# A change to a kernel

A Trainium2 kernel in raw Bass. Each change is traced through the code before it is run; then its result is given, and at the end why.

## The inputs

From the reference program:

~~~python
D_MODEL = 1024
BATCH = 1
SEQ = 256
DEPTH = 2
HEAD_DIM = 64
Q_BLOCK = 128
NSA_HEADS = 8
NSA_KV_HEADS = 2
CMP_LEN = 32
CMP_STRIDE = 16
CMP_HIDDEN = 256
SLC_LEN = 64
SLC_TOPN = 16
NSA_WINDOW = 512
FORCE_SCORE = 1e4
SB_HEADS = 4
SWA_HEADS = 4
SWA_KV_HEADS = 2
SWA_WINDOW = 128
NUM_BUCKETS = 32
MAX_DISTANCE = 128
N_BIAS_HEADS = NSA_HEADS + SWA_HEADS
D_FF = 2816
NORM_EPS = 1e-6
NEG_INF = -1e30
N_BRANCHES = 3
SPLIT_SIZES = (
    NSA_HEADS * HEAD_DIM,
    NSA_KV_HEADS * HEAD_DIM, NSA_KV_HEADS * HEAD_DIM,
    NSA_KV_HEADS * HEAD_DIM, NSA_KV_HEADS * HEAD_DIM,
    NSA_KV_HEADS * HEAD_DIM, NSA_KV_HEADS * HEAD_DIM,
    3 * NSA_HEADS,
    SB_HEADS * HEAD_DIM, SB_HEADS * HEAD_DIM, SB_HEADS * HEAD_DIM,
    SWA_HEADS * HEAD_DIM, SWA_KV_HEADS * HEAD_DIM, SWA_KV_HEADS * HEAD_DIM,
    N_BRANCHES * D_MODEL,
)
D_IN = sum(SPLIT_SIZES)
SPLIT_POINTS = tuple(int(p) for p in np.cumsum(SPLIT_SIZES)[:-1])
CHUNK = 64
N_MEM = 256
D_MIX = D_MODEL
def setup_inputs(seed=0):
    out = dict(first_inputs(seed))
    for name, value in second_inputs(seed + 1).items():
        if name != "x":
            out[name + "_2"] = value
    return out
def setup_inputs(seed=0):
    import zlib
    import numpy as np
    out = dict(_drawn_inputs(seed))
    spreads = {}
    factors = {'nsa_q_norm': 5.378,
     'nsa_k_norm': 4.363,
     'swa_q_norm': 8.0,
     'swa_k_norm': 3.403,
     'swa_sinks': 3.377,
     'gla_norm_g_2': 8.0,
     'b_s_2': 3.865,
     'sgu_ln_g_2': 5.336,
     'sgu_ln_b_2': 6.545,
     'b_router_2': 3.273}
    for name, (base, spread) in spreads.items():
        noise = np.random.default_rng([zlib.crc32(name.encode()), seed]).standard_normal(out[name].shape)
        drawn = base * np.exp(spread * noise) if base else spread * noise
        out[name] = __import__('jax').numpy.asarray(drawn.astype(out[name].dtype))
    for name, factor in factors.items():
        out[name] = (out[name] * factor).astype(out[name].dtype)
    return out
~~~

## The kernel

This version passes the check below. Parts that the changes do not touch are left out, as marked.

~~~python
import math
from contextlib import ExitStack, contextmanager
import numpy as np
import concourse.bass as bass
from concourse import mybir
F32 = mybir.dt.float32
F32R = mybir.dt.float32r
ALU = mybir.AluOpType
ACT = mybir.ActivationFunctionType
AX = mybir.AxisListType
P = 128
S = 256
T = S // P
D = 1024
K = D // P
L = 2
F = 2816
FP = F // 256
FR = F // 256
HD = 64
D_IN = 5656
W1 = 202
N1 = D_IN // W1
D_IN2 = 2576
W2 = 184
N2 = D_IN2 // W2
SLOTS = 4
SLOT = 2048
NE = 16
DE = 512
NG_ = 4
EG = NE // NG_
NCMP = 15
# ... lines 34 to 36 left out
ALPHA = (2.0 * L) ** 0.25
# ... lines 38 to 41 left out
V_F1, V_MIX, V_F2, V_POS, V_QN, V_KN, V_WQN, V_WKN, V_GN, V_BS = 0, 8, 16, 24, 40, 41, 42, 43, 44, 48
VL = 52
(O_ID, O_MB, O_MS, O_MC, O_MCN, O_SB, O_SBN, O_U, O_ONE, O_REV, O_CHO, O_FLIP, O_NTH) = (
    0, 128, 384, 640, 670, 700, 1084, 1468, 1596, 1724, 1852, 1854, 1982)
CONW = 2110
DVE1, DVE2 = 103, 115
NLOAD = 1 + L * (3 + 1 + 8 + 2) + 5
UNITS = [(2, 0, 0), (2, 0, 1)] + [(k, g, t) for k in range(2) for g in range(2) for t in range(T)]
NU = len(UNITS)
def both(u):
    return sum(t for _, _, t in UNITS[:u])
class Ring:
    def __init__(self):
        self.v, self.n = 0, 0
    def next(self):
        self.n += 1
        return (self.n - 1) % SLOTS
    def full(self):
        return self.v * (16 // SLOTS) + 16 * ((self.n - 1) // SLOTS + 1)
    def done(self):
        return self.v + SLOTS + self.n
class Count:
    def __init__(self):
        self.v, self.n = 0, 0
class Steps:
    def __init__(self, eng, sem):
        self.eng, self.sem, self.v, self.n = eng, sem, 0, 0
    def link(self, ins):
        ins.then_inc(self.sem, 1)
        self.n += 1
        self.eng.wait_ge(self.sem, self.v + self.n)
def wait_apart(eng, sem, value, held, least):
    value = eng.compute_val(value)
    eng.wait_ge(held, least)
    eng.wait_ge(sem, value)
@contextmanager
def loop(eng, count, *counters):
    before = [(c.v, c.n) for c, _ in counters]
    with eng.Fori(0, count) as i:
        for (c, per), (v, n) in zip(counters, before):
            c.v = v + i * per
        yield i
        for (c, per), (v, n) in zip(counters, before):
            assert c.n - n == per, f"a turn has {c.n - n} steps, not {per}"
    for (c, per), (v, n) in zip(counters, before):
        c.v, c.n = v, n + count * per
def build(nc, a, out, con, hot_rev, hot, scratch):
    ctx = ExitStack()
    with ctx:
        def sb(name, shape, dtype=F32):
            return ctx.enter_context(nc.sbuf_tensor(name, shape, dtype))[:]
        def over(name, shape, at):
            return nc.alloc_sbuf_tensor_at(name, shape, F32R, offset=at).ap()
        def sem(name):
            return ctx.enter_context(nc.semaphore(name))
        CON = sb("CON", [P, CONW])
        IDENT = CON[:, O_ID:O_ID + P]
        X = sb("X", [P, T, D])
        TMP = sb("TMP", [P, T, D])
        HTH = sb("HTH", [P, K, S], F32R)
        HTL = sb("HTL", [P, K, S], F32R)
        at_ring = nc.sbuf_base
        RINGS = sb("RINGS", [P, SLOTS, SLOT])
        at_proj = nc.sbuf_base
        PROJ = sb("PROJ", [P, T, D_IN])
        TT = sb("TT", [P, 20, S])
        QKN = sb("QKN", [P, T, 18, HD])
        KD = sb("KD", [P, T, 5, 2, 2, HD])
        BIAS = sb("BIAS", [P, 12, S])
        BIASC = sb("BIASC", [P, 16, NCMP])
        at_pr = nc.sbuf_base
        PR = sb("PR", [P, 2, 4, S])
        PT = sb("PT", [P, 2, 2, 512])
        Y = sb("Y", [P, T, D])
        LV = sb("LV", [P, VL + 2])
        VECT = sb("VECT", [P, L * VL])
        VEC = sb("VEC", [L * VL, P])
        HS = sb("HS", [64, 2, 256])
        HST = sb("HST", [P, 2, 64])
        HSTV = sb("HSTV", [P, 2, 4, 32])
        KCN = sb("KCN", [64, 2, HD])
        KCT = sb("KCT", [P, 64])
        VCB = sb("VCB", [P, 4, HD])
        PC = sb("PC", [P, 16, 32])
        SMALL = sb("SMALL", [P, 512])
        SINK = sb("SINK", [P, L, 4])
        NEGH = sb("NEGH", [P, 64])
        WAB = sb("WAB", [17, S])
        AT = sb("AT", [32, S])
        BR = sb("BR", [P, NE])
        GATE = sb("GATE", [P, NE, T])
        GCUR = sb("GCUR", [P, 4])
        GSEAT = sb("GSEAT", [P, NE])
        CROWDED = ctx.enter_context(nc.sbuf_tensor("CROWDED", [P, 1], mybir.dt.int32))[:]
        COEF = sb("COEF", [P, 2, 4])
        SINKL = sb("SINKL", [P, 4])
        YD = sb("YD", [P, 256])
        RTN = sb("RTN", [P, 8])
        RTC = sb("RTC", [P, 128])
        RB = sb("RB", [32, 12])
        RBP = sb("RBP", [32, 3, 2, 2])
        def flat(x):
            return x.rearrange("p t n -> p (t n)")
        SEAT = flat(PROJ)[:, 0:1024].rearrange("p (g t n) -> p g t n", g=NG_, t=T)
        SEATT = flat(TMP)[:, 0:1024].rearrange("p (g t n) -> p g t n", g=NG_, t=T)
        XSEAT = flat(TMP)[:, 1024:2048].rearrange("p (k n) -> p k n", n=P)
        YSEAT = flat(PROJ)[:, 1024:1024 + NG_ * D]
        PROJ2 = flat(PROJ)[:, 0:T * D_IN2].rearrange("p (t n) -> p t n", t=T)
        RH = over("RH", [P, 2, SLOT], at_pr)
        RL = over("RL", [P, SLOTS, SLOT], at_ring)
        GH, GL = (over(n, [P, 22, S], at_proj + 4 * i * 22 * S) for i, n in enumerate(("GH", "GL")))
        MEMH, MEML = (over(n, [P, K, S], at_proj + 4 * (T * D_IN2 + i * K * S)) for i, n in enumerate(("MEMH", "MEML")))
        EHH, EHL = (over(n, [P, 4, S], at_proj + 4 * (T * D_IN2 + 2 * K * S + i * 4 * S)) for i, n in enumerate(("EHH", "EHL")))
        HT, GT, MEMT, EH = (HTH, HTL), (GH, GL), (MEMH, MEML), (EHH, EHL)
        BTF = flat(KD.rearrange("p t a b c d -> p t (a b c d)"))[:, 0:2048]
        BT = BTF.rearrange("p (a r n) -> p a r n", a=2, r=16)
        HOTR = flat(PROJ)[0:32, 0:512]
        HOT = flat(PROJ)[0:32, 512:1024]
        VBIAS = flat(PROJ)[0:12, 1024:1536]
        BFLIP = flat(PROJ)[:, 2048:2048 + 12 * S].rearrange("p (h n) -> p h n", h=12)
        SIL = flat(Y)[:, 0:1024].rearrange("p (a n) -> p a n", a=2)
        HIDDEN = flat(Y)[:, 1024:2048].rearrange("p (a k n) -> p a k n", a=2, k=2)
        EX = flat(TMP)[:, 0:1536].rearrange("p (h n) -> p h n", h=4)
        GX = PR.rearrange("p u h n -> p (u h n)")[:, 0:1024].rearrange("p (h n) -> p h n", h=4)
        ZS = PR.rearrange("p u h n -> p (u h n)")[:, 0:1536].rearrange("p (h n) -> p h n", h=4)
        LNGB = flat(BIAS)[:, 0:2 * D].rearrange("p (g n) -> p g n", g=2)
        SGB = flat(BIAS)[:, 2 * D:2 * D + 1024].rearrange("p (g n) -> p g n", g=2)
        STATE = BTF[:, 0:1280].rearrange("p (c h v) -> p c h v", c=5, h=2)
        WST = BTF[:, 1280:1792].rearrange("p (g t) -> p g t", g=4)
        VX = flat(PROJ)[:, 0:2048].rearrange("p (t n) -> p t n", t=2)
        PXT = flat(PROJ)[:, 2048:4096].rearrange("p (b h n) -> p b h n", b=2, h=4)
        KDEC = QKN[:, :, 0:4, :].rearrange("p t h d -> p t (h d)")
        KEXP = QKN[:, :, 4:8, :].rearrange("p t h d -> p t (h d)")
        OH = SMALL[:, 476:484].rearrange("p (t g) -> p t g", t=T)
        def spread(ap, at, n):
            return bass.AP(tensor=ap.tensor, offset=ap.offset, ap=[*ap.ap[:at], [0, n], *ap.ap[at:]])
        PS = ctx.enter_context(nc.psum_tensor("PS", [P, 8, 512], F32))[:]
        ring_full = [sem(f"ring_full{i}") for i in range(SLOTS)]
        chunks_done = sem("chunks_done")
        consts_loaded = sem("consts_loaded")
        x_loaded = sem("x_loaded")
        mem_loaded = sem("mem_loaded")
        bias_row = sem("bias_row")
        rb_ready = sem("rb_ready")
# ... lines 186 to 199 left out
        ht_h = sem("ht_h")
        ht_l = sem("ht_l")
# ... lines 202 to 238 left out
        o_taken = sem("o_taken")
# ... lines 240 to 304 left out
        def tr1(l, k):
            return l * 5 + k
        def tr2(l, k):
            return 1 + 5 * L + l * 4 + k
        def st1(l, k):
            return l * 3 + k
        def st2(l, k):
            return 3 * L + l * 3 + k
        x_view = a["x"][0].rearrange("(t p) n -> p t n", p=P)
        out_view = out[0].rearrange("(t p) n -> p t n", p=P)
        block = ctx.enter_context(nc.Block())
        @block.sync
        def _(sp):
            ring = Ring()
            def load(src, shape_fn):
                slot = ring.next()
                sp.wait_ge(chunks_done, ring.v + ring.n)
                sp.dma_start(shape_fn(RINGS[:, slot, :]), src).then_inc(ring_full[slot], 16)
            def cols(w, l, c0, n):
                src = w[l].rearrange("(k p) n -> p k n", p=P)[:, :, bass.ds(c0, n)]
                load(src, lambda r: r[:, 0:src.shape[1] * n].rearrange("p (k n) -> p k n", n=n))
            def rows(w, l, r0, n=D):
                src = w[l, bass.ds(r0, 2 * P), :].rearrange("(k p) n -> p k n", p=P)
                load(src, lambda r: r[:, 0:2 * n].rearrange("p (k n) -> p k n", n=n))
# ... lines 329 to 340 left out
            def swiglu(l, n):
                def pair(j):
                    cols(a[n + "_w_gate"], l, j * 256, 256)
                    cols(a[n + "_w_up"], l, j * 256, 256)
                many(FP, pair, 2)
                many(FR, lambda j: rows(a[n + "_w_down"], l, j * 256))
# ... lines 347 to 372 left out
                def expert(e):
                    for i in range(2):
                        for w in (a["w_gate_2"], a["w_up_2"]):
                            src = w[l].rearrange("e (k p) n -> p e k n", p=P)[:, bass.ds(e, 1), :, i * 256:(i + 1) * 256]
                            load(src.rearrange("p e k n -> p (e k) n"), lambda r: r.rearrange("p (k n) -> p k n", n=256))
                    for i in range(2):
                        src = a["w_down_2"][l].rearrange("e (k p) n -> p e k n", p=P)[:, bass.ds(e, 1), 2 * i:2 * i + 2, :]
                        load(src.rearrange("p e k n -> p (e k) n"), lambda r: r.rearrange("p (k n) -> p k n", n=D))
                many(NE, expert, 6)
        @block.gpsimd
        def _(pool):
            steps = Steps(pool, pool_step)
            nload = 0
            nc.gpsimd.dma_start(CON, con).then_inc(consts_loaded, 16)
            nload += 1
            for l in range(L):
                b = l * VL
                for name, at, n in (("ffn1_norm", V_F1, 8), ("mix_norm", V_MIX, 8), ("ffn2_norm", V_F2, 8)):
                    nc.gpsimd.dma_start(VEC[b + at:b + at + n, :], a[name][l].rearrange("(k p) -> k p", p=P)).then_inc(consts_loaded, 16)
                    nload += 1
                nc.gpsimd.dma_start(VEC[b + V_POS:b + V_POS + 16, :],
                                    a["nsa_cmp_pos"][l].rearrange("(r q) d -> r (q d)", q=2)).then_inc(consts_loaded, 16)
                nload += 1
                for name, at in (("nsa_q_norm", V_QN), ("nsa_k_norm", V_KN), ("swa_q_norm", V_WQN), ("swa_k_norm", V_WKN)):
                    for h in range(2):
                        nc.gpsimd.dma_start(VEC[b + at:b + at + 1, h * HD:(h + 1) * HD], a[name][l:l + 1, :]).then_inc(consts_loaded, 16)
                        nload += 1
                nc.gpsimd.dma_start(VEC[b + V_GN:b + V_GN + 4, :], a["gla_norm_g_2"][l].rearrange("(k p) -> k p", p=P)).then_inc(consts_loaded, 16)
                nc.gpsimd.dma_start(VEC[b + V_BS:b + V_BS + 4, :], a["b_s_2"][l]).then_inc(consts_loaded, 16)
                nload += 2
            nc.gpsimd.dma_start(RB, a["rel_bias"]).then_inc(consts_loaded, 16)
            nc.gpsimd.dma_start(HOTR, hot_rev).then_inc(consts_loaded, 16)
            nc.gpsimd.dma_start(HOT, hot).then_inc(consts_loaded, 16)
            nc.gpsimd.dma_start(SINK.rearrange("p l h -> p (l h)"),
                                a["swa_sinks"].rearrange("l h -> (l h)").rearrange("(o n) -> o n", o=1).to_broadcast([P, L * 4])).then_inc(consts_loaded, 16)
            nc.gpsimd.dma_start(BR, a["b_router_2"].rearrange("(o n) -> o n", o=1).to_broadcast([P, NE])).then_inc(consts_loaded, 16)
            nload += 5
# ... lines 410 to 419 left out
            def row_rstd(n, eps):
                wait_apart(pool, squares_ready, n + 1, zeroed, 1)
                steps.link(nc.gpsimd.tensor_scalar(SMALL[:, 2:4], SMALL[:, 0:2], 1.0 / D, eps, ALU.mult, ALU.add))
                nc.gpsimd.tensor_tensor(SMALL[:, 4:6], SMALL[:, 2:4], NEGH[:, 0:2], ALU.pow).then_inc(rstd_ready, 1)
# ... lines 424 to 445 left out
        def _(pe):
# ... lines 447 to 449 left out
            def take():
                slot = ring.next()
                pe.wait_ge(ring_full[slot], ring.full())
                return RINGS[:, slot, :]
            def split_products(width, early, items):
                slot = ring.next()
                par = (ring.n - 1) % 2
                splits.n += 1
                pe.wait_ge(wh_ready, splits.v + splits.n)
                listed = items(RH[:, par, 0:width], RL[:, slot, 0:width])
                def rounded(dst, a_, b_, start, stop, left):
                    mm(dst, a_[0], b_[0], start=start, stop=False)
                    mm(dst, a_[0], b_[1], start=False, stop=False) if left else mm(dst, a_[1], b_[0], start=False, stop=False)
                def rest(dst, a_, b_, start, stop, left):
                    return mm(dst, a_[1], b_[0], start=False, stop=stop) if left else mm(dst, a_[0], b_[1], start=False, stop=stop)
                for item in listed[:early]:
                    rounded(*item)
                pe.wait_ge(wl_ready, splits.v + splits.n)
                for item in listed[:early]:
                    last = rest(*item)
                for item in listed[early:]:
                    rounded(*item)
                    last = rest(*item)
                last.then_inc(chunks_done, 1)
            def to_columns(bank, rhs):
                def items(wh, wl):
                    wh, wl = (w.rearrange("p (k n) -> p k n", n=256) for w in (wh, wl))
                    return [(PS[:, bank, c * S:(c + 1) * S], (wh[:, k, c * P:(c + 1) * P], wl[:, k, c * P:(c + 1) * P]),
                             (rhs[0][:, k, :], rhs[1][:, k, :]), k == 0, k == K - 1, True) for c in range(2) for k in range(K)]
                split_products(SLOT, K, items)
            def to_rows(width, bank_of, lhs, at=0):
                def items(wh, wl):
                    wh, wl = (w.rearrange("p (k n) -> p k n", n=width) for w in (wh, wl))
                    return [(PS[:, bank_of(t), at * t:at * t + width], (lhs[0][:, k, t * P:(t + 1) * P], lhs[1][:, k, t * P:(t + 1) * P]),
                             (wh[:, k, :], wl[:, k, :]), k == 0, k == K - 1, False) for t in range(T) for k in range(K)]
                split_products(K * width, K if at else 2 * K, items)
            def add_rows(bank, lhs, k0, first, end, tiles=T):
                def items(wh, wl):
                    wh, wl = (w.rearrange("p (k n) -> p k n", n=D) for w in (wh, wl))
                    return [(PS[:, bank + 2 * t + h, :], (lhs[0][:, k0 + k, t * P:(t + 1) * P], lhs[1][:, k0 + k, t * P:(t + 1) * P]),
                             (wh[:, k, h * 512:(h + 1) * 512], wl[:, k, h * 512:(h + 1) * 512]), first and k == 0, end and k == 1, False)
                            for k in range(2) for t in range(tiles) for h in range(2)]
                split_products(SLOT, 4 * tiles, items)
            def transpose_rows(src, n):
                pe.wait_ge(ht_l, n * 4 + 4)
                pe.wait_ge(src_ready, n + 1)
                for b in range(4):
                    for k in range(2):
                        for t in range(T):
                            last = nc.tensor.transpose(PS[:, b, k * S + t * P:k * S + (t + 1) * P],
                                                       src[:, t, (2 * b + k) * P:(2 * b + k + 1) * P], IDENT)
                    last.then_inc(tr_ready, 1)
            def ht_wait(n):
                wait_apart(pe, ht_l, n * 4 + 8, consts_loaded, 16 * NLOAD)
            def swiglu(l, f):
                n = tr1(l, 4 * f)
                transpose_rows(TMP, n)
                ht_wait(n)
                def pair(j, par):
                    for u in range(2):
                        if u == 0:
                            pe.wait_ge(hidden_ready, l * 22 + f * 11 + j + 1)
                        to_columns(2 * par + u, HT)
                with loop(pe, 5, (ring, 4), (splits, 4)) as i:
                    for j in range(2):
                        pair(i * 2 + j, j)
                pair(10, 0)
                for j in range(FR):
                    pe.wait_ge(hidden_ready, l * 22 + f * 11 + j + 3)
                    add_rows(4, GT, 2 * j, j == 0, j == FR - 1)
            def rows_product(lhs, nchunk, bank, k0=0):
                for j in range(nchunk):
                    add_rows(bank, lhs, k0 + 2 * j, j == 0, j == nchunk - 1)
            def project(base, width, j, par):
                pe.wait_ge(proj_a, base + j + 1)
                pe.wait_ge(proj_d, base + j + 1)
                to_rows(width, lambda t: 2 * par + t, HT)
            pe.sem_inc(chunks_done, SLOTS)
            pe.wait_ge(consts_loaded, 16 * NLOAD)
            nc.tensor.transpose(PS[:, 4, 0:L * VL], VEC, IDENT[0:L * VL, 0:L * VL]).then_inc(vec_ready, 1)
            pe.wait_ge(rb_ready, 1)
            mm(PS[0:12, 5, :], RBP.rearrange("p g b a -> p (g b a)"), HOTR, start=True, stop=True).then_inc(hot_ready, 1)
            for t in range(T):
# ... lines 533 to 542 left out
            with loop(pe, L, (ring, C1), (splits, S1)) as l:
                swiglu(l, 0)
                n = tr1(l, 1)
                transpose_rows(TMP, n)
                ht_wait(n)
                with loop(pe, N1 // 4, (ring, 4), (splits, 4)) as i:
                    for j in range(4):
                        project(l * N1, W1, i * 4 + j, j % 2)
                pe.wait_ge(proj_a, l * N1 + N1 + 2)
                pe.wait_ge(proj_d, l * N1 + N1 + 2)
                pe.wait_ge(heads_ready, l + 1)
                pe.wait_ge(keys_copied, l + 1)
# ... lines 555 to 601 left out
                def scores(u):
                    kind, g, t = UNITS[u]
                    nk = (t + 1) * P
                    n = l * NU + u
                    if u >= 2:
                        pe.wait_ge(sc_taken, n - 1)
                    for h in range(4):
                        if kind < 2:
                            q, kk, hp = (4 * g + h) // 2, 6 + 2 * kind + g, 64 * (h % 2)
                        else:
                            q, kk, hp = 4 + h // 2, 10 + h // 2, 64 * (h % 2)
                        last = mm(PS[:, 2 * (u % 2) + h % 2, (h // 2) * S:(h // 2) * S + nk], TT[hp:hp + 64, q, t * P:(t + 1) * P],
                                  TT[hp:hp + 64, kk, 0:nk], start=True, stop=True)
                    last.then_inc(sc_ready, 1)
                def values(u):
                    kind, g, t = UNITS[u]
                    n = l * NU + u
                    pe.wait_ge(exp_ready, n + 1)
                    if u >= 1:
                        pe.wait_ge(pt_a, n)
                        if both(u):
                            pe.wait_ge(pt_d, l * both(NU) + both(u))
                    for b in range(t + 1):
                        for h in range(4):
                            last = nc.tensor.transpose(PS[:, 4 + b, h * P:(h + 1) * P], PR[:, u % 2, h, b * P:(b + 1) * P], IDENT)
                    last.then_inc(pt_ready, 1)
                    pe.wait_ge(pt_a, n + 1)
                    if t:
                        pe.wait_ge(pt_d, l * both(NU) + both(u + 1))
                    pe.wait_ge(o_taken, l * (NU + 1) + max(u, 1))
                    for h in range(4):
                        vc = (VS if kind == 0 else VW) + g * HD if kind < 2 else WV + (h // 2) * HD
                        for b in range(t + 1):
                            s_ = 2 * (h % 2) + h // 2
                            last = mm(PS[:, 6 + u % 2, h * HD:(h + 1) * HD], PT[:, u % 2, b, s_ * P:(s_ + 1) * P], PROJ[:, b, vc:vc + HD],
                                      start=(b == 0), stop=(b == t))
                    last.then_inc(o_ready, 1)
# ... lines 639 to 653 left out
                for u in range(NU):
                    if u + 1 < NU:
                        scores(u + 1)
                    values(u)
                pe.wait_ge(sc_taken, l * NU + NU)
                for h in range(4):
                    hp = 64 * (h % 2)
# ... lines 661 to 679 left out
                last.then_inc(osb_ready, 1)
                n = tr1(l, 2)
                transpose_rows(Y, n)
                ht_wait(n)
                rows_product(HT, 2, 0)
                rows_product(HT, 1, 4, k0=4)
                pe.wait_ge(rows_taken, l + 1)
                rows_product(HT, 1, 0, k0=6)
                n = tr1(l, 3)
                transpose_rows(Y, n)
                ht_wait(n)
                rows_product(HT, 4, 4)
                swiglu(l, 1)
            pe.wait_ge(mem_loaded, 16)
            transpose_rows(TMP, 5 * L)
            ht_wait(5 * L)
            with loop(pe, L, (ring, C2), (splits, S2)) as l:
                n = tr2(l, 0)
                transpose_rows(X, n)
                ht_wait(n)
                with loop(pe, N2 // 4, (ring, 4), (splits, 4)) as i:
                    for j in range(4):
                        project(L * N1 + l * N2, W2, i * 4 + j, j % 2)
                for j in range(N2 // 4 * 4, N2):
                    project(L * N1 + l * N2, W2, j, j % 2)
                w = take()[:, 0:512]
                for g in range(4):
                    last = nc.tensor.transpose(PS[:, 7, g * P:(g + 1) * P], w[:, g * P:(g + 1) * P], IDENT)
# ... lines 708 to 754 left out
                last.then_inc(mix_ready, 1)
                n = tr2(l, 1)
                transpose_rows(Y, n)
                ht_wait(n)
                rows_product(HT, 4, 4)
                n = tr2(l, 2)
                transpose_rows(X, n)
                ht_wait(n)
                for j in range(8):
                    if j >= 2:
                        pe.wait_ge(qk_a if j % 2 == 0 else qk_d, l * 4 + j // 2)
                    to_columns(j % 2, HT if j < 4 else MEMT)
                for j in range(4):
                    if j >= 2:
                        pe.wait_ge(vx_a, l * 4 + j - 1)
# ... lines 770 to 865 left out
        def _(act):
            ring = Ring()
            steps = Steps(act, act_step)
            A = nc.scalar.activation
            def chunk():
                ring.next()
                act.wait_ge(chunks_done, ring.done())
            def squares(n, extra=0):
                act.wait_ge(x_ready, n + 1 + extra)
                A(TMP[:, 0, :], X[:, 0, :], ACT.Square, accum_out=SMALL[:, 0:1])
                A(TMP[:, 1, :], X[:, 1, :], ACT.Square, accum_out=SMALL[:, 1:2]).then_inc(squares_ready, 1)
            def ht_copy(n, dst, gains=None, tiles=K):
                for b in range(4):
                    act.wait_ge(tr_ready, n * 4 + b + 1)
                    if gains is None or 2 * b >= tiles:
                        A(dst[0][:, 2 * b:2 * b + 2, :], PS[:, b, :].rearrange("p (k n) -> p k n", k=2), ACT.Copy).then_inc(ht_h, 1)
                    else:
                        A(dst[0][:, 2 * b, :], PS[:, b, 0:S], ACT.Copy, scale=LV[:, gains + 2 * b:gains + 2 * b + 1])
                        A(dst[0][:, 2 * b + 1, :], PS[:, b, S:2 * S], ACT.Copy, scale=LV[:, gains + 2 * b + 1:gains + 2 * b + 2]).then_inc(ht_h, 1)
            ahead, splits = Ring(), Count()
            def split(width=SLOT, back=2):
                slot = ahead.next()
                par = (ahead.n - 1) % 2
                splits.n += 1
                act.wait_ge(ring_full[slot], ahead.full())
                act.wait_ge(chunks_done, ahead.v + SLOTS + ahead.n - back)
                A(RH[:, par, 0:width], RINGS[:, slot, 0:width], ACT.Copy).then_inc(wh_ready, 1)
            def silu(index, par):
                chunk()
                act.wait_ge(hidden_ready, index + 1)
                A(SIL[:, par, :], PS[:, 2 * par, :], ACT.Silu).then_inc(silu_ready, 1)
                split()
                chunk()
                split()
            def swiglu(l, f, gains):
                squares(st1(l, 2 * f))
                split()
                split()
                ht_copy(tr1(l, 4 * f), HT, gains)
                with loop(act, 5, (ring, 4), (ahead, 4), (splits, 4)) as i:
                    for j in range(2):
                        silu(l * 22 + f * 11 + i * 2 + j, j)
                silu(l * 22 + f * 11 + 10, 0)
                for j in range(FR - 2):
                    chunk()
                    split()
                ring.n += 2
            def project(width, j, par, more=True, to=PROJ):
                chunk()
                if more:
                    split(K * width)
                A(to[:, 0, bass.ds(j * width, width)], PS[:, 2 * par, 0:width], ACT.Copy).then_inc(proj_a, 1)
            act.dma_start(X, x_view).then_inc(x_loaded, 16)
            act.sem_inc(proj_a, 2)
            act.sem_inc(seat_a, 1)
            with loop(act, L, (ring, C1), (ahead, C1), (splits, S1), (steps, 1)) as l:
                act.wait_ge(lv_ready, l + 1)
# ... lines 923 to 977 left out
                def copies(u):
                    act.wait_ge(pt_ready, l * NU + u + 1)
                    A(PT[:, u % 2, 0, :], PS[:, 4, :], ACT.Copy).then_inc(pt_a, 1)
# ... lines 981 to 1080 left out
                def expert(e, more=True):
                    for p in range(2):
                        silu(22 * L + l * 2 * NE + e * 2 + p, p)
                    for j in range(2):
                        chunk()
                        if more:
                            split()
# ... lines 1088 to 1125 left out
        def _(dve):
# ... lines 1127 to 1129 left out
            V = nc.vector
            TTn, TSc = V.tensor_tensor, V.tensor_scalar
            XF, TMPF, YF = flat(X), flat(TMP), flat(Y)
            LOW = PS[:, 0:4, :].rearrange("p b n -> p (b n)")
            HIGH = PS[:, 4:8, :].rearrange("p b n -> p (b n)")
            def chunk():
                ring.next()
                dve.wait_ge(chunks_done, ring.done())
# ... lines 1138 to 1149 left out
            def split(width=SLOT):
                slot = ahead.next()
                par = (ahead.n - 1) % 2
                splits.n += 1
                dve.wait_ge(wh_ready, splits.v + splits.n)
                TTn(RL[:, slot, 0:width], RINGS[:, slot, 0:width], RH[:, par, 0:width].bitcast(F32), ALU.subtract).then_inc(wl_ready, 1)
            def rms_rows(n):
                dve.wait_ge(rstd_ready, n + 1)
                TSc(TMP[:, 0, :], X[:, 0, :], SMALL[:, 4:5], None, ALU.mult)
                TSc(TMP[:, 1, :], X[:, 1, :], SMALL[:, 5:6], None, ALU.mult).then_inc(src_ready, 1)
# ... lines 1160 to 1173 left out
            def swiglu(l, f, gains):
                rms_rows(st1(l, 2 * f))
                split()
                split()
                ht_copy(tr1(l, 4 * f), HT, gains)
                with loop(dve, 5, (ring, 4), (ahead, 4), (splits, 4), (steps, 4)) as i:
                    for j in range(2):
                        hidden(l * 22 + f * 11 + i * 2 + j, j, [x[:, bass.ds(i * 4 + 2 * j, 2), :] for x in GT])
                hidden(l * 22 + f * 11 + 10, 0, [x[:, 20:22, :] for x in GT])
                for j in range(FR - 2):
                    split()
                ring.n += FR - 1
                chunk()
                V.scalar_tensor_tensor(XF, HIGH, 0.5, XF, ALU.mult, ALU.add).then_inc(x_ready, 1)
            def project(width, j, par, more=True, to=PROJ):
                if more:
                    split(K * width)
                chunk()
                V.tensor_copy(to[:, 1, bass.ds(j * width, width)], PS[:, 2 * par + 1, 0:width]).then_inc(proj_d, 1)
            def four(x):
                return x.rearrange("p (a b) -> p b a", b=2)
# ... lines 1195 to 1217 left out
            with loop(dve, L, (ring, C1), (ahead, C1), (splits, S1), (steps, DVE1)) as l:
# ... lines 1219 to 1300 left out
                def softmax(u):
                    kind, g, t = UNITS[u]
                    nk = (t + 1) * P
                    c = 16 * (u % 2)
                    n = l * NU + u
                    dve.wait_ge(sc_ready, n + 1)
                    if u >= 2:
                        dve.wait_ge(pt_ready, n - 1)
                    h0 = 4 * g if kind < 2 else 8
                    for r in range(2):
                        last = TTn(PR[:, u % 2, 2 * r:2 * r + 2, 0:nk], PS[:, 2 * (u % 2) + r, :].rearrange("p (h n) -> p h n", h=2)[:, :, 0:nk],
                                   BIAS[:, h0 + 2 * r:h0 + 2 * r + 2, S - nk:S], ALU.add)
                    last.then_inc(sc_taken, 1)
                    dve.wait_ge(sc_taken, n + 1)
                    link(V.tensor_reduce(SMALL[:, 220 + c:224 + c], PR[:, u % 2, :, 0:nk], AX.X, ALU.max))
                    if kind == 2:
                        sink = four(SINKL)
                        mx = SMALL[:, 220 + c:224 + c].rearrange("p (b a) -> p b a", b=2)
                        link(TTn(mx, mx, sink, ALU.max))
                        link(TTn(SMALL[:, 216 + c:220 + c].rearrange("p (b a) -> p b a", b=2), sink, mx, ALU.subtract))
                    TSc(SMALL[:, 208 + c:212 + c], SMALL[:, 220 + c:224 + c], -1.0, None, ALU.mult).then_inc(sc_max, 1)
                def outputs(u):
                    kind, g, t = UNITS[u]
                    c = 16 * (u % 2)
                    dve.wait_ge(exp_ready, l * NU + u + 1)
                    den = SMALL[:, 212 + c:216 + c]
                    if kind == 2:
                        link(TTn(den, den, SMALL[:, 216 + c:220 + c], ALU.add))
                    link(V.reciprocal(COEF[:, u % 2, :], den))
                    if kind < 2:
                        gate = four(PROJ[:, t, NG + 8 * (kind + 1) + 4 * g:NG + 8 * (kind + 1) + 4 * g + 4])
                        co = COEF[:, u % 2, :].rearrange("p (b a) -> p b a", b=2)
                        link(TTn(co, co, gate, ALU.mult))
                    if t:
                        dve.wait_ge(pt_ready, l * NU + u + 1)
                        V.tensor_copy(PT[:, u % 2, 1, :], PS[:, 5, :]).then_inc(pt_d, 1)
                    dve.wait_ge(o_ready, l * NU + u + 1)
                    src = PS[:, 6 + u % 2, 0:256].rearrange("p (a b d) -> p b a d", a=2, b=2)
                    co = spread(COEF[:, u % 2, :].rearrange("p (b a) -> p b a", b=2), 3, HD)
                    if kind == 2:
                        TTn(Y[:, t, 768:1024].rearrange("p (a b d) -> p b a d", a=2, b=2), src, co, ALU.mult).then_inc(o_taken, 1)
                    else:
                        link(TTn(YD.rearrange("p (a b d) -> p b a d", a=2, b=2), src, co, ALU.mult))
                        y = Y[:, t, g * 256:(g + 1) * 256]
                        TTn(y, y, YD, ALU.add).then_inc(o_taken, 1)
                softmax(0)
                dve.wait_ge(oc_ready, l + 1)
                for t in range(T):
                    last = TTn(Y[:, t, 0:512].rearrange("p (h r d) -> p r h d", h=4, r=2), PS[:, 6 + t, :].rearrange("p (r h d) -> p r h d", r=2, h=4),
                               spread(SMALL[:, 336:352].rearrange("p (r t h) -> p t r h", r=2, t=2)[:, t], 3, HD), ALU.mult)
                last.then_inc(o_taken, 1)
                for u in range(NU):
                    if u + 1 < NU:
                        softmax(u + 1)
                    outputs(u)
                dve.wait_ge(z_copied, l + 1)
                V.scalar_tensor_tensor(flat(EX), flat(ZS), -1.0, flat(ZS), ALU.mult, ALU.min).then_inc(z_abs, 1)
                dve.wait_ge(z_ln, l + 1)
# ... lines 1359 to 1404 left out
            with loop(dve, L, (ring, C2), (ahead, C2), (splits, S2), (steps, DVE2)) as l:
# ... lines 1406 to 1523 left out
                R = SMALL[:, 256:288]
# ... lines 1525 to 1568 left out
                def take_rows(e, gate, rows):
                    ring.next()
                    chunk()
                    for t, row in enumerate(rows):
                        last = V.scalar_tensor_tensor(row, PS[:, 4 + 2 * t:6 + 2 * t, :].rearrange("p b n -> p (b n)"), gate[:, t:t + 1],
                                                      row, ALU.mult, ALU.add)
                    last.then_inc(moe_taken, 1)
                    dve.wait_ge(moe_taken, l * (NE + 1) + e + 2)
                def expert(e, gate, more):
                    for p in range(2):
                        hidden(22 * L + l * 2 * NE + e * 2 + p, p, [x[:, 2 * p:2 * p + 2, :] for x in EH])
                    if more:
                        split()
                        split()
                    take_rows(e, gate, (TMP[:, 0, :], TMP[:, 1, :]))
                def seated_expert(e, gate, row):
                    for p in range(2):
                        hidden(22 * L + l * 2 * NE + e * 2 + p, p, [x[:, 2 * p:2 * p + 2, 0:P] for x in EH], P, True)
                        ahead.n += 4 * (1 - p)
                        split()
                    take_rows(e, gate, (row,))
# ... lines 1590 to 1595 left out
                    def two(i, more=True):
                        link(V.tensor_copy(GCUR, GATE[:, bass.ds(i * 2, 2), :].rearrange("p e t -> p (e t)")))
                        for j in range(2):
                            expert(i * 2 + j, GCUR[:, 2 * j:2 * j + 2], more or j == 0)
# ... lines 1600 to 1638 left out
def t5_bucket(dist):
    d = np.maximum(dist, 0)
    df = np.maximum(d, 1).astype(np.float32)
    large = 16 + (np.log(df / np.float32(16)) / np.float32(math.log(8)) * np.float32(16)).astype(np.int32)
    return np.where(d < 16, d, np.minimum(large, 31))
# ... lines 1644 to 1671 left out
def kernel(**inputs):
# ... lines 1673 to 1678 left out
    aps = {n: nc.dram_tensor(n, x.shape, F32, kind="ExternalInput").ap() for n, x in arrays.items()}
    out = nc.dram_tensor("out", (1, S, D), F32, kind="ExternalOutput").ap()
    scratch = nc.dram_tensor("bias_scratch", (12, 512), F32, kind="Internal").ap()
# ... lines 1682 to 1685 left out
~~~

## The check

Each version is built for the chip and then run in the instruction-level simulator with its race detector on. The run must end, and the outputs must be finite and agree with the reference within bounds. A version can fail by a data race, a semaphore race, a deadlock, NaN or inf, wrong values, a read of memory that it has not written, or a refusal by the build. The simulator fills memory that was never written with NaN and refuses most reads of bytes that still belong to an earlier tile.

## Change 1, to the kernel above

~~~diff
--- before.py
+++ after.py
@@ -45,7 +45,8 @@
     0, 128, 384, 640, 670, 700, 1084, 1468, 1596, 1724, 1852, 1854, 1982)
 CONW = 2110
 DVE1, DVE2 = 103, 115
-NLOAD = 1 + L * (3 + 1 + 8 + 2) + 5
+NVEC = 3 + 1 + 8 + 2
+NLOAD = 1 + NVEC + 5
 UNITS = [(2, 0, 0), (2, 0, 1)] + [(k, g, t) for k in range(2) for g in range(2) for t in range(T)]
 NU = len(UNITS)
 def both(u):
@@ -179,6 +180,7 @@
         ring_full = [sem(f"ring_full{i}") for i in range(SLOTS)]
         chunks_done = sem("chunks_done")
         consts_loaded = sem("consts_loaded")
+        vectors_loaded = sem("vectors_loaded")
         x_loaded = sem("x_loaded")
         mem_loaded = sem("mem_loaded")
         bias_row = sem("bias_row")
@@ -312,6 +314,22 @@
             return 3 * L + l * 3 + k
         x_view = a["x"][0].rearrange("(t p) n -> p t n", p=P)
         out_view = out[0].rearrange("(t p) n -> p t n", p=P)
+        def load_vectors(eng, l, loaded):
+            nload, b = 0, l * VL
+            for name, at, n in (("ffn1_norm", V_F1, 8), ("mix_norm", V_MIX, 8), ("ffn2_norm", V_F2, 8)):
+                eng.dma_start(VEC[b + at:b + at + n, :], a[name][l].rearrange("(k p) -> k p", p=P)).then_inc(loaded, 16)
+                nload += 1
+            eng.dma_start(VEC[b + V_POS:b + V_POS + 16, :],
+                          a["nsa_cmp_pos"][l].rearrange("(r q) d -> r (q d)", q=2)).then_inc(loaded, 16)
+            nload += 1
+            for name, at in (("nsa_q_norm", V_QN), ("nsa_k_norm", V_KN), ("swa_q_norm", V_WQN), ("swa_k_norm", V_WKN)):
+                for h in range(2):
+                    eng.dma_start(VEC[b + at:b + at + 1, h * HD:(h + 1) * HD], a[name][l:l + 1, :]).then_inc(loaded, 16)
+                    nload += 1
+            eng.dma_start(VEC[b + V_GN:b + V_GN + 4, :], a["gla_norm_g_2"][l].rearrange("(k p) -> k p", p=P)).then_inc(loaded, 16)
+            eng.dma_start(VEC[b + V_BS:b + V_BS + 4, :], a["b_s_2"][l]).then_inc(loaded, 16)
+            nload += 2
+            return nload
         block = ctx.enter_context(nc.Block())
         @block.sync
         def _(sp):
@@ -385,21 +403,7 @@
             nload = 0
             nc.gpsimd.dma_start(CON, con).then_inc(consts_loaded, 16)
             nload += 1
-            for l in range(L):
-                b = l * VL
-                for name, at, n in (("ffn1_norm", V_F1, 8), ("mix_norm", V_MIX, 8), ("ffn2_norm", V_F2, 8)):
-                    nc.gpsimd.dma_start(VEC[b + at:b + at + n, :], a[name][l].rearrange("(k p) -> k p", p=P)).then_inc(consts_loaded, 16)
-                    nload += 1
-                nc.gpsimd.dma_start(VEC[b + V_POS:b + V_POS + 16, :],
-                                    a["nsa_cmp_pos"][l].rearrange("(r q) d -> r (q d)", q=2)).then_inc(consts_loaded, 16)
-                nload += 1
-                for name, at in (("nsa_q_norm", V_QN), ("nsa_k_norm", V_KN), ("swa_q_norm", V_WQN), ("swa_k_norm", V_WKN)):
-                    for h in range(2):
-                        nc.gpsimd.dma_start(VEC[b + at:b + at + 1, h * HD:(h + 1) * HD], a[name][l:l + 1, :]).then_inc(consts_loaded, 16)
-                        nload += 1
-                nc.gpsimd.dma_start(VEC[b + V_GN:b + V_GN + 4, :], a["gla_norm_g_2"][l].rearrange("(k p) -> k p", p=P)).then_inc(consts_loaded, 16)
-                nc.gpsimd.dma_start(VEC[b + V_BS:b + V_BS + 4, :], a["b_s_2"][l]).then_inc(consts_loaded, 16)
-                nload += 2
+            nload += load_vectors(pool, 0, consts_loaded)
             nc.gpsimd.dma_start(RB, a["rel_bias"]).then_inc(consts_loaded, 16)
             nc.gpsimd.dma_start(HOTR, hot_rev).then_inc(consts_loaded, 16)
             nc.gpsimd.dma_start(HOT, hot).then_inc(consts_loaded, 16)
@@ -451,7 +455,7 @@
                 slot = ring.next()
                 pe.wait_ge(ring_full[slot], ring.full())
                 return RINGS[:, slot, :]
-            def split_products(width, early, items):
+            def split_products(width, early, items, ht=None):
                 slot = ring.next()
                 par = (ring.n - 1) % 2
                 splits.n += 1
@@ -462,7 +466,9 @@
                     mm(dst, a_[0], b_[1], start=False, stop=False) if left else mm(dst, a_[1], b_[0], start=False, stop=False)
                 def rest(dst, a_, b_, start, stop, left):
                     return mm(dst, a_[1], b_[0], start=False, stop=stop) if left else mm(dst, a_[0], b_[1], start=False, stop=stop)
-                for item in listed[:early]:
+                for i, item in enumerate(listed[:early]):
+                    if ht is not None and i < K and i % 2 == 0:
+                        ht_wait(ht, i // 2)
                     rounded(*item)
                 pe.wait_ge(wl_ready, splits.v + splits.n)
                 for item in listed[:early]:
@@ -471,18 +477,18 @@
                     rounded(*item)
                     last = rest(*item)
                 last.then_inc(chunks_done, 1)
-            def to_columns(bank, rhs):
+            def to_columns(bank, rhs, ht=None):
                 def items(wh, wl):
                     wh, wl = (w.rearrange("p (k n) -> p k n", n=256) for w in (wh, wl))
                     return [(PS[:, bank, c * S:(c + 1) * S], (wh[:, k, c * P:(c + 1) * P], wl[:, k, c * P:(c + 1) * P]),
                              (rhs[0][:, k, :], rhs[1][:, k, :]), k == 0, k == K - 1, True) for c in range(2) for k in range(K)]
-                split_products(SLOT, K, items)
-            def to_rows(width, bank_of, lhs, at=0):
+                split_products(SLOT, K, items, ht)
+            def to_rows(width, bank_of, lhs, at=0, ht=None):
                 def items(wh, wl):
                     wh, wl = (w.rearrange("p (k n) -> p k n", n=width) for w in (wh, wl))
                     return [(PS[:, bank_of(t), at * t:at * t + width], (lhs[0][:, k, t * P:(t + 1) * P], lhs[1][:, k, t * P:(t + 1) * P]),
                              (wh[:, k, :], wl[:, k, :]), k == 0, k == K - 1, False) for t in range(T) for k in range(K)]
-                split_products(K * width, K if at else 2 * K, items)
+                split_products(K * width, K if at else 2 * K, items, ht)
             def add_rows(bank, lhs, k0, first, end, tiles=T):
                 def items(wh, wl):
                     wh, wl = (w.rearrange("p (k n) -> p k n", n=D) for w in (wh, wl))
@@ -499,33 +505,35 @@
                             last = nc.tensor.transpose(PS[:, b, k * S + t * P:k * S + (t + 1) * P],
                                                        src[:, t, (2 * b + k) * P:(2 * b + k + 1) * P], IDENT)
                     last.then_inc(tr_ready, 1)
-            def ht_wait(n):
-                wait_apart(pe, ht_l, n * 4 + 8, consts_loaded, 16 * NLOAD)
+            def ht_wait(n, bank=3):
+                wait_apart(pe, ht_l, n * 4 + bank + 5, consts_loaded, 16 * NLOAD)
             def swiglu(l, f):
                 n = tr1(l, 4 * f)
                 transpose_rows(TMP, n)
-                ht_wait(n)
-                def pair(j, par):
+                def pair(j, par, ht=None):
                     for u in range(2):
                         if u == 0:
                             pe.wait_ge(hidden_ready, l * 22 + f * 11 + j + 1)
-                        to_columns(2 * par + u, HT)
+                        to_columns(2 * par + u, HT, ht if u == 0 else None)
+                pair(0, 0, n)
                 with loop(pe, 5, (ring, 4), (splits, 4)) as i:
                     for j in range(2):
-                        pair(i * 2 + j, j)
-                pair(10, 0)
+                        pair(i * 2 + 1 + j, 1 - j)
                 for j in range(FR):
                     pe.wait_ge(hidden_ready, l * 22 + f * 11 + j + 3)
                     add_rows(4, GT, 2 * j, j == 0, j == FR - 1)
-            def rows_product(lhs, nchunk, bank, k0=0):
+            def rows_product(lhs, nchunk, bank, k0=0, ht=None):
                 for j in range(nchunk):
+                    if ht is not None:
+                        ht_wait(ht, k0 // 2 + j)
                     add_rows(bank, lhs, k0 + 2 * j, j == 0, j == nchunk - 1)
-            def project(base, width, j, par):
+            def project(base, width, j, par, ht=None):
                 pe.wait_ge(proj_a, base + j + 1)
                 pe.wait_ge(proj_d, base + j + 1)
-                to_rows(width, lambda t: 2 * par + t, HT)
+                to_rows(width, lambda t: 2 * par + t, HT, ht=ht)
             pe.sem_inc(chunks_done, SLOTS)
             pe.wait_ge(consts_loaded, 16 * NLOAD)
+            pe.wait_ge(vectors_loaded, 16 * NVEC * (L - 1))
             nc.tensor.transpose(PS[:, 4, 0:L * VL], VEC, IDENT[0:L * VL, 0:L * VL]).then_inc(vec_ready, 1)
             pe.wait_ge(rb_ready, 1)
             mm(PS[0:12, 5, :], RBP.rearrange("p g b a -> p (g b a)"), HOTR, start=True, stop=True).then_inc(hot_ready, 1)
@@ -544,10 +552,11 @@
                 swiglu(l, 0)
                 n = tr1(l, 1)
                 transpose_rows(TMP, n)
-                ht_wait(n)
-                with loop(pe, N1 // 4, (ring, 4), (splits, 4)) as i:
+                for j in range(4):
+                    project(l * N1, W1, j, j % 2, n if j == 0 else None)
+                with loop(pe, N1 // 4 - 1, (ring, 4), (splits, 4)) as i:
                     for j in range(4):
-                        project(l * N1, W1, i * 4 + j, j % 2)
+                        project(l * N1, W1, i * 4 + 4 + j, j % 2)
                 pe.wait_ge(proj_a, l * N1 + N1 + 2)
                 pe.wait_ge(proj_d, l * N1 + N1 + 2)
                 pe.wait_ge(heads_ready, l + 1)
@@ -613,7 +622,7 @@
                         last = mm(PS[:, 2 * (u % 2) + h % 2, (h // 2) * S:(h // 2) * S + nk], TT[hp:hp + 64, q, t * P:(t + 1) * P],
                                   TT[hp:hp + 64, kk, 0:nk], start=True, stop=True)
                     last.then_inc(sc_ready, 1)
-                def values(u):
+                def transposed(u):
                     kind, g, t = UNITS[u]
                     n = l * NU + u
                     pe.wait_ge(exp_ready, n + 1)
@@ -625,6 +634,9 @@
                         for h in range(4):
                             last = nc.tensor.transpose(PS[:, 4 + b, h * P:(h + 1) * P], PR[:, u % 2, h, b * P:(b + 1) * P], IDENT)
                     last.then_inc(pt_ready, 1)
+                def values(u):
+                    kind, g, t = UNITS[u]
+                    n = l * NU + u
                     pe.wait_ge(pt_a, n + 1)
                     if t:
                         pe.wait_ge(pt_d, l * both(NU) + both(u + 1))
@@ -654,7 +666,10 @@
                 for u in range(NU):
                     if u + 1 < NU:
                         scores(u + 1)
-                    values(u)
+                    transposed(u)
+                    if u:
+                        values(u - 1)
+                values(NU - 1)
                 pe.wait_ge(sc_taken, l * NU + NU)
                 for h in range(4):
                     hp = 64 * (h % 2)
@@ -687,8 +702,7 @@
                 rows_product(HT, 1, 0, k0=6)
                 n = tr1(l, 3)
                 transpose_rows(Y, n)
-                ht_wait(n)
-                rows_product(HT, 4, 4)
+                rows_product(HT, 4, 4, ht=n)
                 swiglu(l, 1)
             pe.wait_ge(mem_loaded, 16)
             transpose_rows(TMP, 5 * L)
@@ -696,12 +710,11 @@
             with loop(pe, L, (ring, C2), (splits, S2)) as l:
                 n = tr2(l, 0)
                 transpose_rows(X, n)
-                ht_wait(n)
+                for j in range(N2 % 4):
+                    project(L * N1 + l * N2, W2, j, j % 2, n if j == 0 else None)
                 with loop(pe, N2 // 4, (ring, 4), (splits, 4)) as i:
                     for j in range(4):
-                        project(L * N1 + l * N2, W2, i * 4 + j, j % 2)
-                for j in range(N2 // 4 * 4, N2):
-                    project(L * N1 + l * N2, W2, j, j % 2)
+                        project(L * N1 + l * N2, W2, i * 4 + 2 + j, j % 2)
                 w = take()[:, 0:512]
                 for g in range(4):
                     last = nc.tensor.transpose(PS[:, 7, g * P:(g + 1) * P], w[:, g * P:(g + 1) * P], IDENT)
@@ -755,15 +768,13 @@
                 last.then_inc(mix_ready, 1)
                 n = tr2(l, 1)
                 transpose_rows(Y, n)
-                ht_wait(n)
-                rows_product(HT, 4, 4)
+                rows_product(HT, 4, 4, ht=n)
                 n = tr2(l, 2)
                 transpose_rows(X, n)
-                ht_wait(n)
                 for j in range(8):
                     if j >= 2:
                         pe.wait_ge(qk_a if j % 2 == 0 else qk_d, l * 4 + j // 2)
-                    to_columns(j % 2, HT if j < 4 else MEMT)
+                    to_columns(j % 2, HT if j < 4 else MEMT, n if j == 0 else None)
                 for j in range(4):
                     if j >= 2:
                         pe.wait_ge(vx_a, l * 4 + j - 1)
@@ -916,6 +927,8 @@
                     split(K * width)
                 A(to[:, 0, bass.ds(j * width, width)], PS[:, 2 * par, 0:width], ACT.Copy).then_inc(proj_a, 1)
             act.dma_start(X, x_view).then_inc(x_loaded, 16)
+            for l in range(1, L):
+                load_vectors(act, l, vectors_loaded)
             act.sem_inc(proj_a, 2)
             act.sem_inc(seat_a, 1)
             with loop(act, L, (ring, C1), (ahead, C1), (splits, S1), (steps, 1)) as l:
@@ -1319,7 +1332,7 @@
                         link(TTn(mx, mx, sink, ALU.max))
                         link(TTn(SMALL[:, 216 + c:220 + c].rearrange("p (b a) -> p b a", b=2), sink, mx, ALU.subtract))
                     TSc(SMALL[:, 208 + c:212 + c], SMALL[:, 220 + c:224 + c], -1.0, None, ALU.mult).then_inc(sc_max, 1)
-                def outputs(u):
+                def weights(u):
                     kind, g, t = UNITS[u]
                     c = 16 * (u % 2)
                     dve.wait_ge(exp_ready, l * NU + u + 1)
@@ -1334,12 +1347,15 @@
                     if t:
                         dve.wait_ge(pt_ready, l * NU + u + 1)
                         V.tensor_copy(PT[:, u % 2, 1, :], PS[:, 5, :]).then_inc(pt_d, 1)
+                def outputs(u):
+                    kind, g, t = UNITS[u]
                     dve.wait_ge(o_ready, l * NU + u + 1)
                     src = PS[:, 6 + u % 2, 0:256].rearrange("p (a b d) -> p b a d", a=2, b=2)
                     co = spread(COEF[:, u % 2, :].rearrange("p (b a) -> p b a", b=2), 3, HD)
                     if kind == 2:
                         TTn(Y[:, t, 768:1024].rearrange("p (a b d) -> p b a d", a=2, b=2), src, co, ALU.mult).then_inc(o_taken, 1)
                     else:
+                        dve.wait_ge(o_taken, l * (NU + 1) + u + 1)
                         link(TTn(YD.rearrange("p (a b d) -> p b a d", a=2, b=2), src, co, ALU.mult))
                         y = Y[:, t, g * 256:(g + 1) * 256]
                         TTn(y, y, YD, ALU.add).then_inc(o_taken, 1)
@@ -1352,7 +1368,10 @@
                 for u in range(NU):
                     if u + 1 < NU:
                         softmax(u + 1)
-                    outputs(u)
+                    weights(u)
+                    if u:
+                        outputs(u - 1)
+                outputs(NU - 1)
                 dve.wait_ge(z_copied, l + 1)
                 V.scalar_tensor_tensor(flat(EX), flat(ZS), -1.0, flat(ZS), ALU.mult, ALU.min).then_inc(z_abs, 1)
                 dve.wait_ge(z_ln, l + 1)
~~~

### Trace

1. Hunks in order.
- `NVEC = 14`, `NLOAD = 1 + NVEC + 5 = 20`; new semaphore `vectors_loaded`; new `load_vectors` writing rows of `VEC`. Pool loads l = 0.
- PE: `split_products`, `to_columns`, `to_rows`, `rows_product`, `project` gain `ht`; `ht_wait(n, bank)` waits on `ht_l`.
- PE `swiglu`: pair 0 peeled. Projections: four chunks peeled for N1, two for N2.
- PE waits `vectors_loaded` before the VEC transpose.
- PE attention: `values` split into `transposed(u)` and `values(u-1)`; banks 4..7, PR, PT.
- `rows_product(..., ht=n)` at two sites; `to_columns(..., n if j == 0)`.
- ACT: 14 more DMAs for l = 1.
- DVE: `outputs` split into `weights(u)` and `outputs(u-1)`, new wait on `o_taken`; COEF, YD, Y, PT.

2. Vector loads. `load_vectors` issues 3 + 1 + 8 + 2 = 14 DMAs. Pool: 1 + 14 + 5 = 20 = NLOAD, so `consts_loaded` reaches 320. ACT: 14 × 16 = 224, and PE waits `16 * NVEC * (L - 1)` = 224. This is the full sum, which the Trainium skill's DMA page requires before data counts as landed. Rows written: l = 0 gives 0..51, l = 1 gives 52..103, disjoint. Within a layer, 0-7, 8-15, 16-23, 24-39, 40-43 (two halves each), 44-47 and 48-51 cover all 52. The transpose reads 104 rows and PE holds both waits, so nothing unwritten is read. The DMAs are plain fp32 DRAM to SBUF, legal on ACT's queue. The Python `l` of the ACT load loop is rebound by `as l`. Any other reader of VEC in left-out lines cannot be checked; the visible one goes through `vec_ready`.

3. Is the per-bank threshold right? The old final wait was `n*4+8` and `transpose_rows` waits `n*4+4`, so four copies lie between. Bank b is then at `n*4+4+b+1` = `n*4+bank+5`; bank 3 gives the old 8. The DVE half of `ht_copy` is left out; one increment per bank in order is what the total of four and ACT's loop suggest. The low part is the PSUM value less `HTH`, so it must follow ACT's high copy of that bank.

4. Which HT tiles does a wait cover? Transposes put tiles 2b and 2b+1 in bank b. In `to_columns` the first eight items are c = 0, k = 0..7; waits at i = 0, 2, 4, 6 name banks 0..3 exactly for those k. `early` is K, so all four run before the c = 1 items. In `to_rows`, items are t = 0, k = 0..7 first, then t = 1. In `rows_product`, j = 0 reads k = 0, 1 after bank 0; j = 3 reads 6, 7 after bank 3. Every read is covered.

5. Could an early matmul overwrite a transpose bank still being read? `pair(0, 0, n)` writes bank 0 with u = 0, after bank 0's `ht_l`. Bank 1 belongs to u = 1, after all four waits. `to_rows` with par 0 writes bank 0 for t = 0, and bank 1 only from i = 8. `to_columns(0, ...)` is the same. `rows_product(HT, 4, 4, ht=n)` writes banks 4..7. Their earlier DVE readers precede `src_ready` through the data in Y, and any earlier ACT reader precedes its first `ht_copy`, which `ht_l` of bank 0 implies. Bank collisions are closed.

6. Peeled loops. swiglu: pair 0, then i = 0 gives j = 1 (par 1), 2 (par 0); i = 2 gives 5, 6; i = 4 gives 9, 10. Chunks are 2 + 5·4 = 22, as before. N1 = 28: 0..3, then six trips: i = 0 gives 4..7, i = 5 gives 24..27. N2 = 14: 0, 1, then i = 0 gives 2..5, i = 2 gives 10..13, where `j % 2` keeps the parity. Each turn still has four chunks, so `ring.full()` advances by 16 per slot and the RH parity is fixed. `hidden_ready` for pair 0 is `l*22+f*11+1`, the old first-trip value. ACT and DVE keep their own loop cuts but count the same chunks.

7. Deadlock through the later HT wait? PE now waits `wh_ready` before `ht_l`. swiglu's ACT side does `split(); split(); ht_copy`, and `ht_copy` needs only `tr_ready`, posted before any product. At other sites the ACT order is left out, but either order of those works, since neither needs a product of this group.

8. Attention, PE trips. u = 0: scores(1), transposed(0). u = 1: scores(2), transposed(1), values(0). u = 5: scores(6), transposed(5), values(4). u = 9: transposed(9), values(8), then values(9).
Does `PT[:, u % 2]` get overwritten before use? copies(5) and the DVE copy for 5 wait for `pt_ready` of 5, attached to a transpose issued after values(3), the last reader of that half. The Trainium skill's TensorE page says matmuls complete in program order, so values(3) has ended. Banks 4 and 5: transposed(5) waits `pt_a` ≥ l·10+5 and `pt_d` for both(5). Closed.

9. Output banks and COEF. values(5) writes bank 7, last read by outputs(3); it waits `o_taken` ≥ l·11+5, which is the initial one plus outputs 0..3. For u = 0 and 1 the threshold is 1, freeing both banks from the first outputs. weights(u) writes `COEF[:, u % 2]` in DVE trip u; outputs(u-2), its reader, stood in trip u-1. weights(u) lies between write and read of the other half only. `SMALL` 212+c of u-1 is read by a linked op before softmax(u+1) permits the next exponentials. PR: softmax(u+1) still waits `pt_ready` for transposed(u-1).

10. YD and Y read-modify-write. The old code had intervening waits between units; now `outputs(u)` waits `o_taken` ≥ l·11+u+1. For u = 2 that is 3: initial, outputs(0), outputs(1). For u = 9 it is 10. All come earlier on DVE, so the wait can be met, and it orders both YD reuse and Y. Only DVE increments it in the printed lines, so no ambiguous increment appears. Link count is unchanged; `DVE1` holds.

11. Cycle test across engines. DVE trip u: softmax(u+1) needs scores(u+1); weights(u) needs exp(u) and `pt_ready` of u; outputs(u-1) needs values(u-1), which PE issues after transposed(u). transposed(u) needs exp(u), whose softmax was in DVE trip u-1, and copies(u-1). Nothing there needs outputs(u-1). `exps` and ACT's trip order are left out, but exp(u+1) before copies(u), or the reverse, both close.

12. A removed implication: formerly `pt_d` of unit 9 followed outputs(8) on DVE; now it precedes it. Could PE after the loop touch bank 6 early? PE then waits `sc_taken`, which guards banks 0..3, and later phases go through `z_copied` and `z_abs`, after outputs(9). The exact banks of the z product are left out; the printed wait names the score banks.

13. Weighing. No fault is found. The riskiest access is the first matmul into bank 0 while banks 1..3 are still being copied, closed by `ht_wait(ht, i // 2)`; next is PT reuse, closed by `pt_ready` after values(u-2). Residual doubt lies in unseen lines after the attention loop and in how many registers the extra `compute_val` calls use. The forecast is a pass.

Verdict before the run: it passes the check (chance of passing: 86 in 100).

### Result

The version passed the check.

## Why change 1 passed

A near version failed with a data race:

~~~text
PsumBankConflict: PSUM bank conflict (core 0): PE WRITE(PS) and the earlier DVE READ(PS) both use PSUM bank 1, partitions 0-31, and nothing orders them: the earlier instruction is DVE instruction #317 and engine PE is only synchronized with DVE instructions through #316.
Prior Instruction I-9007 : DVE TensorTensor wait:S[ht_h]>=R[DVE_tmp_9004] out=[dt.float32r@HTL_set+512:[[2048, 128], [1, 512]]] in=[dt.float32@PS_set+512:[[4096, 128], [1, 512]], dt.float32@HTH_set+512:[[2048, 128], [1, 512]]] op=AluOpType.subtract  update:S[ht_l]++1
[cut]
~~~

From that version to this one:

~~~diff
--- before.py
+++ after.py
@@ -696,8 +696,9 @@
                 n = tr1(l, 2)
                 transpose_rows(Y, n)
-                rows_product(HT, 2, 0, ht=n)
-                rows_product(HT, 1, 4, k0=4, ht=n)
+                ht_wait(n)
+                rows_product(HT, 2, 0)
+                rows_product(HT, 1, 4, k0=4)
                 pe.wait_ge(rows_taken, l + 1)
-                rows_product(HT, 1, 0, k0=6, ht=n)
+                rows_product(HT, 1, 0, k0=6)
                 n = tr1(l, 3)
                 transpose_rows(Y, n)
~~~

The easiest place to break is the site `n = tr1(l, 2)`. `transpose_rows(Y, n)` fills banks 0 to 3, and ACT and DVE copy them out one by one. Next, `rows_product(HT, 2, 0)` calls `add_rows` with bank 0, whose items write `PS[:, bank + 2 * t + h, :]`. Its first chunk therefore writes all of banks 0 to 3, although it reads only HT tiles 0 and 1. The kept `ht_wait(n)` defaults to `bank=3`, so every copy has ended before that write.

The near version passed `ht=n` instead, so j = 0 waited only for bank 0. Its message shows a DVE subtract reading PSUM bank 1 and raising `ht_l`, with PE synchronized only through #316. The PE write is likely the t = 0, h = 1 item; the message does not print it.

The rule comes from the code and the message: a wait must cover the banks written as well as the tiles read. The Trainium skill's PSUM page says such a PE write against a DVE read collides on hardware; not run on a chip here.

The sites that do take `ht` are safe. Both `rows_product(HT, 4, 4, ht=n)` calls write banks 4 to 7. `to_columns` and `to_rows` start in bank 0 and reach bank 1 only after the bank 3 wait.

The trace in hindsight. The forecast was right. Step 5 decided it: it compared the destination banks with the banks still being copied and closed each changed site. It is incomplete, though: steps 1 and 5 never mention that the `tr1(l, 2)` site keeps its full `ht_wait(n)`, which is the line the near version lost. Step 13 credits `ht_wait(ht, i // 2)` alone, while step 5 gives the fuller reason. Steps 3, 7, 11 and 12, and step 5 on earlier readers of banks 4 to 7, rested partly on left-out lines. The pass settles those for the simulator, along with the doubts about lines after the attention loop and about registers. A recount agrees: 320 and 224 for the loads, 22, 28 and 14 chunks, `o_taken` offsets 3 and 10.

To carry over. When a full wait before a product is split into per-bank waits, check which PSUM banks the first matmuls write as well as which tiles they read. Keep the full wait where those banks are still being copied out.
